# A change to a kernel

A Trainium2 kernel in raw Bass. Each change is traced through the code before it is run; then its result is given, and at the end why.

## The inputs

From the reference program:

~~~python
D_MODEL = 1024
BATCH = 1
SEQ = 2048
DEPTH = 1
CHUNK = 64
Q_BLOCK = 128
N_MEM = 256
EPS = 1e-6
ROPE_THETA = 500000.0
SB_HEADS = 8
SB_HEAD_DIM = D_MODEL // 16
SB_WIDTH = SB_HEADS * SB_HEAD_DIM
DF_HEADS = 4
DF_QK_DIM = D_MODEL // 32
DF_V_DIM = 2 * DF_QK_DIM
DF_WIDTH = DF_HEADS * DF_V_DIM
DF_ROT_DIMS = DF_QK_DIM // 4
MEM_HEADS = 4
MEM_HEAD_DIM = D_MODEL // 16
MEM_WIDTH = MEM_HEADS * MEM_HEAD_DIM
MIX_WIDTH = SB_WIDTH + DF_WIDTH + MEM_WIDTH
PROJ_SIZES = (SB_WIDTH, SB_WIDTH, SB_WIDTH, SB_WIDTH,
              2 * DF_HEADS * DF_QK_DIM, 2 * DF_HEADS * DF_QK_DIM,
              DF_WIDTH, DF_WIDTH,
              MEM_WIDTH, MEM_WIDTH)
PROJ_WIDTH = sum(PROJ_SIZES)
kernel_name = 'hymba_stickbreak_diffattn_memxattn_block'
_drawn_inputs = setup_inputs
def setup_inputs(seed: int = 0) -> dict:
    key = jax.random.key(seed)
    ks = jax.random.split(key, 12)
    f32 = jnp.float32
    x = jax.random.normal(ks[0], (BATCH, SEQ, D_MODEL), f32)
    mem = jax.random.normal(ks[1], (BATCH, N_MEM, D_MODEL), f32)
    offset = jax.random.randint(ks[2], (BATCH, 1), 0, 4096, dtype=jnp.int32)
    positions = (offset + jnp.arange(SEQ, dtype=jnp.int32)[None, :]).astype(jnp.int32)
    w_in = jax.random.normal(ks[3], (DEPTH, D_MODEL, PROJ_WIDTH), f32) * D_MODEL ** -0.5
    w_mem_kv = jax.random.normal(ks[4], (DEPTH, D_MODEL, 2 * MEM_WIDTH), f32) * D_MODEL ** -0.5
    w_out = jax.random.normal(ks[5], (DEPTH, MIX_WIDTH, D_MODEL), f32) * MIX_WIDTH ** -0.5
    g_pre = 1.0 + 0.02 * jax.random.normal(ks[6], (DEPTH, D_MODEL), f32)
    g_post = 1.0 + 0.02 * jax.random.normal(ks[7], (DEPTH, D_MODEL), f32)
    g_mem = 1.0 + 0.02 * jax.random.normal(ks[8], (DEPTH, D_MODEL), f32)
    g_subln = 1.0 + 0.02 * jax.random.normal(ks[9], (DEPTH, DF_V_DIM), f32)
    df_lambda = 0.1 * jax.random.normal(ks[10], (DEPTH, 4, DF_QK_DIM), f32)
    return {'x': x, 'mem': mem, 'positions': positions, 'w_in': w_in, 'w_mem_kv': w_mem_kv,
            'w_out': w_out, 'g_pre': g_pre, 'g_post': g_post, 'g_mem': g_mem,
            'g_subln': g_subln, 'df_lambda': df_lambda}
def setup_inputs(seed=0):
    import zlib
    import numpy as np
    out = dict(_drawn_inputs(seed))
    spreads = {}
    factors = {'g_post': 4.056, 'g_mem': 8.0, 'g_subln': 5.688, 'df_lambda': 4.744}
    for name, (base, spread) in spreads.items():
        noise = np.random.default_rng([zlib.crc32(name.encode()), seed]).standard_normal(out[name].shape)
        drawn = base * np.exp(spread * noise) if base else spread * noise
        out[name] = __import__('jax').numpy.asarray(drawn.astype(out[name].dtype))
    for name, factor in factors.items():
        out[name] = (out[name] * factor).astype(out[name].dtype)
    return out
~~~

## The kernel

This version passes the check below. Parts that the changes do not touch are left out, as marked.

~~~python
from contextlib import ExitStack
import math
import numpy as np
import concourse.bass as bass
from concourse import mybir
F32 = mybir.dt.float32
F32R = mybir.dt.float32r
BF16 = mybir.dt.bfloat16
I32 = mybir.dt.int32
ACT = mybir.ActivationFunctionType
ALU = mybir.AluOpType
AXX = mybir.AxisListType.X
P = 128
D = 1024
S = 2048
DC = D // P
SB = S // P
TQ = 512
NT = S // TQ
NMEM = 256
EPS = 1e-6
HD = 64
SB_H, DF_H, M_H = 8, 4, 4
DQ = 32
V_W = (SB_H + DF_H) * HD
WIDE, NARROW = 256, 128
# ... lines 27 to 34 left out
SB_STEPS = [(t, kb, max(0, kb - 4 * t)) for t in range(NT) for kb in range(4 * t + 4)]
N_ST = len(SB_STEPS)
SB_LAST = {t: max(i for i, s in enumerate(SB_STEPS) if s[0] == t) for t in range(NT)}
Z_BANK = (0, 1, 2, 3, 6)
# ... lines 39 to 42 left out
X_ITEMS = ([("m", 0, n) for n in range(NT)] + [("d", 0, n) for n in range(NT)] + [("m", 1, n) for n in range(NT)]
           + [("d", h, n) for h in (1, 2, 3) for n in range(NT)])
N_X = len(X_ITEMS) // NT
X_SLOT = (-1, -1, 1, 2, 4, 5, 7, 8, 11, 12, 13, 16, 18, 19, 20, 21, 23, 24, 25, 26, 28, 29, 30, 31)
X_AT = {s: [e for e in range(len(X_ITEMS)) if X_SLOT[e] == s] for s in range(-3, 40)}
X_D = [e for e, item in enumerate(X_ITEMS) if item[0] == "d"]
# ... lines 49 to 51 left out
N_SL = DF_H * SB // 2
UNITS = 6
GROUPS = (4, 4, 3, 3, 3)
GROUP_AT = tuple(sum(GROUPS[:g]) for g in range(len(GROUPS)))
N_GR = len(GROUPS)
PAIR = (SB + 1) * P
KEYS = 8 * P
# ... lines 59 to 61 left out
def df_units(s):
    h, big, small = df_pair(s)
    return ([(big, 0, 0, KEYS, m) for m in range(2)] + [(big, KEYS, KEYS, (big + 1) * P - KEYS, m) for m in range(2)]
            + [(small, (big + 1) * P, 0, (small + 1) * P, m) for m in range(2)])
def df_blocks(s, g):
    h, big, small = df_pair(s)
# ... lines 68 to 73 left out
def build(nc, x, mem, positions, w_wide, w_narrow, w_out, g_pre, g_post, g_mem, g_subln,
          df_lambda, const_sq, const_col, out):
    ctx = ExitStack()
    with ctx:
        def sb(name, shape, dt, stack=ctx):
            return stack.enter_context(nc.sbuf_tensor(name, shape, dt))
        def sem(name):
            return ctx.enter_context(nc.semaphore(name))
        def dram(name, shape):
            return nc.dram_tensor(name, shape, F32, kind="Internal").ap()
        v_scr = dram("v_scr", (SB_H + DF_H, S, HD))
        gate_scr = dram("gate_scr", (S, D))
        y_scr = dram("y_scr", (S, D))
        rot_scr = dram("rot_scr", (2, P, S))
        qk_scr = dram("qk_scr", (DF_H, 2, P, S))
        ident = sb("ident", [P, P], F32)
# ... lines 90 to 94 left out
        small = sb("small", [P, 256], F32)
        invf = small[:, 0:1]
        lam = small[:, 1:2]
        qk_scale = sb("qk_scale", [P, 1], F32)
        w_raw = sb("w_raw", [P, DC * WIDE], F32)
        with ExitStack() as a:
            p2 = sb("p2", [P, 2, PAIR], F32, a)
# ... lines 102 to 107 stand in the diff
        ring = sb("ring", [P, 6, TQ], F32)
        v1 = sb("v1", [P, SB, HD + 1], F32)
        acc = sb("acc", [P, 2, 4, HD], F32)
        ps = ctx.enter_context(nc.psum_tensor("ps", [P, 8, 512], F32))
        with ExitStack() as first:
            ht_hi = sb("ht_hi", [P, DC, S], F32R, first)
            ht_lo = sb("ht_lo", [P, DC, S], F32R, first)
# ... lines 115 to 119 left out
            with ExitStack() as a:
                ang = sb("ang", [P, S], F32, a)
                turns = sb("turns", [P, S], F32, a)
                red = sb("red", [P, S], F32, a)
                trig = sb("trig", [P, S], F32, a)
            with ExitStack() as a:
                sb_s = sb("sb_s", [P, S], F32R, a)
                sb_ma = sb("sb_ma", [P, S], F32R, a)
                sb_mb = sb("sb_mb", [P, S], F32R, a)
                sp_hi = sb("sp_hi", [P, 4, TQ], F32R, a)
# ... lines 130 to 139 left out
        with ExitStack() as last:
            wo_hi = sb("wo_hi", [P, DC, D], F32R, last)
            wo_lo = sb("wo_lo", [P, DC, D], F32R, last)
            with ExitStack() as a:
                df_q = sb("df_q", [P, 2, 2, S], F32R, a)
                df_k = sb("df_k", [P, 2, 2, S], F32R, a)
# ... lines 146 to 152 left out
            ob = sb("ob", [P, 2, D], F32, last)
            gpost_b = sb("gpost_b", [P, D], F32, last)
        mem_x, mem_h, mem_g = (ring[:, 2 * i:2 * i + 2, :].rearrange("p a b -> p (a b)") for i in range(3))
        gsub_b = small[:, 64:128]
        lam_in = small[:, 128:256]
        def w_hi(cols, dc):
            return w_hl[:, dc * cols:(dc + 1) * cols]
        def w_lo(cols, dc):
            return w_hl[:, (DC + dc) * cols:(DC + dc + 1) * cols]
        def raw(cols, dc):
            return w_raw[:, dc * cols:(dc + 1) * cols]
        spare = w_hl[:, 2 * DC * NARROW:].rearrange("p (a u n) -> p a u n", a=2, u=2)
# ... lines 165 to 178 stand in the diff
            return small[:, 8 + 8 * k + 4 * u:8 + 8 * k + 4 * u + n]
        const_in, const_ok = sem("const_in"), sem("const_ok")
        x_in = [sem("x_in0"), sem("x_in1")]
        x_sq, x_var, x_ln, x_y0, x_nr, h_rows = (sem(n) for n in ("x_sq", "x_var", "x_ln", "x_y0", "x_nr", "h_rows"))
        ht_ps, ht_hi_ok, ht_lo_ok = sem("ht_ps"), sem("ht_hi_ok"), sem("ht_lo_ok")
        w_raw_in, w_hi_ok, w_lo_ok, w_free = sem("w_raw_in"), sem("w_hi_ok"), sem("w_lo_ok"), sem("w_free")
        vg_ps, vg_ok, vg_e, vg_ch = sem("vg_ps"), sem("vg_ok"), sem("vg_e"), sem("vg_ch")
        vg_out = [sem("vg_out0"), sem("vg_out1")]
        pos_in, trig_ch, trig_val, trig_out = sem("pos_in"), sem("trig_ch"), sem("trig_val"), sem("trig_out")
        sp_ps, sp_act, sp_dve = sem("sp_ps"), sem("sp_act"), sem("sp_dve")
        sb_z, sb_e, sb_ln, sb_sp, sb_hi, sb_lo, sb_cum, sb_w, sb_o, sb_acc, sb_ch = (
            sem("sb_" + n) for n in ("z", "e", "ln", "sp", "hi", "lo", "cum", "w", "o", "acc", "ch"))
        sb_zero = sem("sb_zero")
        sb_v, sb_yout = [sem("sb_v0"), sem("sb_v1")], [sem("sb_yout0"), sem("sb_yout1")]
        mm_in, mm_sq, mm_ch, mm_ln, mm_y0, mm_h, mm_ps, mm_hi, mm_lo, mm_kv, mm_ka, mm_kd = (
            sem("mm_" + n) for n in ("in", "sq", "ch", "ln", "y0", "h", "ps", "hi", "lo", "kv", "ka", "kd"))
        x_pj, m_qhi, m_qlo = sem("x_pj"), sem("m_qhi"), sem("m_qlo")
        m_s, m_mx, m_nm, m_p, m_t, m_pt, m_o, m_rc, m_y = (
            sem("m_" + n) for n in ("s", "mx", "nm", "p", "t", "pt", "o", "rc", "y"))
        m_yout = [sem("m_yout0"), sem("m_yout1")]
# ... lines 199 to 211 stand in the diff
        o_in, o_xr, o_out = ([sem(f"o_{n}{u}") for u in range(2)] for n in ("in", "xr", "out"))
        o_yg, o_tps, o_thi, o_tlo, o_ps, o_sq, o_ch, o_var, o_ln, o_y0, o_nr, o_n, o_fin = (
            sem("o_" + n) for n in ("yg", "tps", "thi", "tlo", "ps", "sq", "ch", "var", "ln", "y0", "nr", "n", "fin"))
        block = ctx.enter_context(nc.Block())
        y_rows = y_scr.rearrange("(t j p) n -> t p j n", j=4, p=P)
# ... lines 217 to 219 left out
        def _(sp):
# ... lines 221 to 223 left out
            sp.dma_start(small[:, 0:1], const_col).then_inc(const_in, 16)
            sp.dma_start(gpre_b[:], g_pre.broadcast_to((P, D))).then_inc(const_in, 16)
            sp.dma_start(gsub_b, g_subln.broadcast_to((P, HD))).then_inc(const_in, 16)
            sp.dma_start(lam_in, df_lambda.broadcast_to((P, 4 * DQ))).then_inc(const_in, 16)
# ... lines 228 to 288 left out
            sp.dma_start(mem_g, g_mem.broadcast_to((P, D))).then_inc(mm_in, 16)
# ... lines 290 to 295 left out
            def load_cos_sin(f):
# ... lines 297 to 299 left out
                n = X_ITEMS[X_D[f]][2]
                for q, dst in enumerate((cos_c, sin_c)):
                    sp.dma_start(dst, rot_scr[q, :, n * TQ:(n + 1) * TQ]).then_inc(df_cs, 16)
            def store_qk(f):
                _, h, n = X_ITEMS[X_D[f]]
                cols = slice(n * TQ, (n + 1) * TQ)
                sp.wait_ge(df_hi, f + 1)
                sp.dma_start(qk_scr[h, 0, :, cols], hi_tmp[:, f % 2, :].bitcast(F32)).then_inc(qk_out[f % 2], 16)
# ... lines 308 to 321 stand in the diff
            load_cos_sin(0)
            for slot in range(N_MT + 4):
                if slot - 1 in X_SPLIT and X_SPLIT[slot - 1] + 1 < N_X:
                    k = X_SPLIT[slot - 1] + 1
                    sp.wait_ge(w_lo_ok, (C_X + k) * DC)
                    sp.dma_start(w_raw_n, w_narrow[C_X + k - C_SB]).then_inc(w_raw_in, 16)
                i = slot - 3
                if 0 <= i < N_MT:
                    sp.wait_ge(m_y, i + 1)
# ... lines 331 to 333 left out
                for e in X_AT[slot - 2]:
                    if e in X_D:
                        f = X_D.index(e)
                        if f + 1 < len(X_D):
                            load_cos_sin(f + 1)
                        store_qk(f)
            for u in range(2):
# ... lines 341 to 348 stand in the diff
                if k >= 2:
                    sp.wait_ge(wo_lo_ok, k - 1)
                sp.dma_start(w_raw[:, (k % 2) * D:(k % 2 + 1) * D], w_out[k * P:(k + 1) * P, :]).then_inc(wo_in[k % 2], 16)
            for k in range(2):
                load_wo(k)
            for s in range(N_SL + 6):
                if s - 2 in WO_SLOT and WO_SLOT[s - 2] + 2 < DC:
                    load_wo(WO_SLOT[s - 2] + 2)
                if s >= 6 and s % 2 == 0:
                    b = (s - 6) // 2
                    sp.wait_ge(df_yok, b + 1)
                    for r4 in range(4):
                        h, *rows = df_pair(2 * b + r4 // 2)
                        qb = rows[r4 % 2]
                        sp.dma_start(y_scr[qb * P:(qb + 1) * P, (SB_H + h) * HD:(SB_H + h + 1) * HD],
                                     acc[:, b % 2, r4, :]).then_inc(df_yout[b % 2], 16)
                h = (s - 3) // 8 - 1
                if s >= 11 and s % 8 == 3 and h + 2 < DF_H:
                    sp.wait_ge(df_z, (h + 1) * 8 * UNITS)
                    load_qk(h + 2)
                    sp.wait_ge(df_o, (h + 1) * 8 * N_GR)
# ... lines 370 to 397 left out
        def _(pe):
            pe.wait_ge(const_ok, 6)
            def transposes(t, u, free):
                pe.wait_ge(h_rows, t + 1)
                for dc in range(DC):
                    if dc % 4 == 0 and free is not None:
                        pe.wait_ge(ht_lo_ok, free + (dc // 4 + 1))
                    mm = pe.transpose(ps[:, 2 * u + dc // 4, (dc % 4) * P:(dc % 4 + 1) * P],
# ... lines 406 to 413 left out
            with pe.Fori(0, N_V + N_G) as c:
                for b in range(8):
                    pe.wait_ge(vg_ok, c * 8 + (b + 1))
                    for r in range(2):
                        s = (2 * b + r) * P
                        dst = ps[:, b, r * WIDE:(r + 1) * WIDE]
                        for dc in range(DC):
# ... lines 421 to 424 left out
                            mm = pe.matmul(dst, ht_lo[:, dc, s:s + P], w_hi(WIDE, dc), start=False, stop=(dc == DC - 1))
# ... lines 426 to 428 left out
            def project(c, n, bank, done, part=None):
                for dc in range(DC) if part is None else range(2 * part, 2 * part + 2):
# ... lines 431 to 435 left out
                    mm = pe.matmul(ps[:, bank, :], w_lo(NARROW, dc), ht_hi[:, dc, cols], start=False, stop=(dc == DC - 1))
# ... lines 437 to 440 left out
            def sb_scores(h, i):
                t, kb, j0 = SB_STEPS[i % N_ST]
# ... lines 443 to 452 left out
                mm = pe.matmul(z, sb_s[:, kb * P:(kb + 1) * P], sb_mb[:, cols], start=False, stop=True)
                if diag:
                    mm = pe.matmul(ps[:, Z_BANK[i % 5], j0 * P:(j0 + 1) * P], ident_b[:], sb_mask[:], start=False, stop=True,
                                   skip_group_check=True)
                mm.then_inc(sb_z, 1)
            def sb_sums(h, i):
                j0 = SB_STEPS[i % N_ST][2]
                pe.wait_ge(sb_lo, h * N_ST + (i + 1))
                for part in (sp_hi, ring_r):
                    mm = pe.matmul(ps[:, Z_BANK[i % 5], j0 * P:TQ], negtri[:], part[:, i % 4, j0 * P:TQ], start=False, stop=True,
                                   skip_group_check=True)
                mm.then_inc(sb_cum, 1)
            def sb_values(h, i):
                t, kb, j0 = SB_STEPS[i % N_ST]
# ... lines 467 to 472 left out
                for j in range(j0, 4):
                    mm = pe.matmul(ps[:, 4 + i % 2, j * (HD + 1):(j + 1) * (HD + 1)], ring[:, 4 + i % 2, j * P:(j + 1) * P],
# ... lines 475 to 504 left out
            for b in range(2):
                pe.wait_ge(mm_h, b + 1)
                for dc in range(DC):
                    if dc % 4 == 0 and b == 1:
                        pe.wait_ge(mm_lo, dc // 4 + 1)
                    mm = pe.transpose(ps[:, dc // 4, (dc % 4) * P:(dc % 4 + 1) * P], mem_h[:, dc * P:(dc + 1) * P], ident[:])
                mm.then_inc(mm_ps, 1)
            pe.wait_ge(mm_lo, 4)
            for k in range(4):
# ... lines 514 to 516 left out
                for dc in range(DC):
                    pe.wait_ge(w_lo_ok, (C_MK + k) * DC + dc + 1)
                    for b in range(2 if k >= 2 else 1):
                        first, end = dc == 0, dc == DC - 1
                        if k < 2:
                            dst, rows = ps[:, 2 + k, 0:NMEM], slice(0, NMEM)
                            pe.matmul(dst, w_hi(NARROW, dc), mt_hi[:, dc, rows], start=first, stop=False)
                            pe.matmul(dst, w_hi(NARROW, dc), mt_lo[:, dc, rows], start=False, stop=False)
                            mm = pe.matmul(dst, w_lo(NARROW, dc), mt_hi[:, dc, rows], start=False, stop=end)
                        else:
                            dst, rows = ps[:, 2 * k + b, 0:P], slice(b * P, (b + 1) * P)
                            pe.matmul(dst, mt_hi[:, dc, rows], w_hi(NARROW, dc), start=first, stop=False)
                            pe.matmul(dst, mt_hi[:, dc, rows], w_lo(NARROW, dc), start=False, stop=False)
                            mm = pe.matmul(dst, mt_lo[:, dc, rows], w_hi(NARROW, dc), start=False, stop=end)
# ... lines 531 to 533 left out
            def x_project(e):
                kind, k, n = X_ITEMS[e]
                if e:
                    before = sum(x < e for x in X_D)
                    if e - 1 in X_D:
                        pe.wait_ge(df_t2, before)
                    else:
                        pe.wait_ge(m_qlo, e - before)
                project(C_X + e // NT, n, 7, x_pj)
            def x_exchange(f):
                pe.wait_ge(df_x, f + 1)
                pe.matmul(ps[:, 7, :], rotperm[:], ring[:, X_SRC, :], start=True, stop=True).then_inc(df_px, 1)
            pe.wait_ge(mm_ka, 4)
            for e in X_AT[-1]:
                x_project(e)
            for i in range(N_MT + 2):
                if i < N_MT:
                    p, qb = i // SB, i % SB
                    if qb % 4 == 0:
                        pe.wait_ge(m_qlo, i // 4 + 1)
                    pe.wait_ge(m_p, max(0, i - 1))
                    cols = slice(qb * P, (qb + 1) * P)
                    for a in range(2):
                        dst, half = ps[:, 2 * (i % 2) + a, 0:NMEM], slice(a * HD, (a + 1) * HD)
                        pe.matmul(dst, qm_hi[half, cols], km_hi[half, p, :], start=True, stop=False)
# ... lines 559 to 567 stand in the diff
                    pe.wait_ge(m_p, k + 1)
# ... lines 569 to 576 stand in the diff
                    pe.wait_ge(m_y, k)
                    pe.wait_ge(m_pt, k + 1)
                    for a in range(2):
                        for b in range(2):
                            mm = pe.matmul(ps[:, 6, a * HD:(a + 1) * HD],
# ... lines 582 to 593 stand in the diff
                    w = min(TQ, keys - g * TQ)
                    mm = pe.matmul(ps[:, 2 * (j % 3) + g, 0:w], df_q[0:3 * DQ, u, m, row * P:(row + 1) * P],
                                   df_k[0:3 * DQ, u, m, first + g * TQ:first + g * TQ + w], start=True, stop=True)
                if first + keys == (row + 1) * P:
                    mm = pe.matmul(ps[:, 2 * (j % 3) + g, w - P:w], ident_b[:], df_mask_qk[:], start=False, stop=True,
                                   skip_group_check=True)
                mm.then_inc(df_z, 1)
            def wait_evac(G):
                if G % N_GR in EVAC_ACT:
                    pe.wait_ge(df_at_a, evacs(G + 1, True))
                else:
                    pe.wait_ge(df_at_d, evacs(G + 1, False))
            def df_turn(s, g):
                G = s * N_GR + g
                first = GROUP_AT[g]
# ... lines 609 to 615 stand in the diff
                mm.then_inc(df_t, 1)
            def df_values(s, g):
                G = s * N_GR + g
                h = df_pair(s)[0]
                if g == 0 and s % 8 == 0:
                    pe.wait_ge(df_v[h % 2], 16 * (h // 2 + 1))
                if g == 0 and s % 2 == 0:
# ... lines 623 to 636 stand in the diff
                    if j < N_GR and 0 <= G < N_SL * N_GR:
                        df_values(G // N_GR, G % N_GR)
            def out_transposes(t, u, free):
                pe.wait_ge(o_yg, t + 1)
                for dc in range(DC):
                    if dc % 4 == 0 and free is not None:
                        pe.wait_ge(o_tlo, free + (dc // 4 + 1))
                    mm = pe.transpose(ps[:, 2 * u + dc // 4, (dc % 4) * P:(dc % 4 + 1) * P],
                                      yb[:, u, dc * P:(dc + 1) * P], ident[:])
                mm.then_inc(o_tps, 1)
            def out_products(t, u, free):
                pe.wait_ge(o_tlo, t * 2 + 2)
                for g in range(2):
                    if free is not None:
                        pe.wait_ge(o_n, free + (g + 1))
                    dst, cols = ps[:, 4 + 2 * u + g, :], slice(g * 512, (g + 1) * 512)
                    for dc in range(DC):
                        pe.matmul(dst, yt_hi[:, u, dc, :], wo_hi[:, dc, cols], start=(dc == 0), stop=False)
                        pe.matmul(dst, yt_hi[:, u, dc, :], wo_lo[:, dc, cols], start=False, stop=False)
                        mm = pe.matmul(dst, yt_lo[:, u, dc, :], wo_hi[:, dc, cols], start=False, stop=(dc == DC - 1))
                    mm.then_inc(o_ps, 1)
            pe.wait_ge(df_r, N_SL // 2)
# ... lines 659 to 672 left out
        def _(act):
# ... lines 674 to 760 left out
            def sb_stack_hi(h, n, k):
                cols = slice(n % NT * TQ, (n % NT + 1) * TQ)
                act.wait_ge(sp_ps, h * NT + (n + 1))
                dst, src, scale = ((sb_ma[0:HD, cols], ps[0:HD, 7, :], HD ** -0.5), (sb_s[HD:P, cols], ps[HD:P, 7, :], 1.0),
# ... lines 765 to 807 left out
            for k in range(4):
# ... lines 809 to 811 left out
                if k < 2:
                    nc.scalar.activation(km_hi[:, k, :], ps[:, 2 + k, 0:NMEM], ACT.Copy).then_inc(mm_ka, 1)
                else:
                    nc.scalar.activation(vm[:, :, (k - 2) * P:(k - 1) * P], ps[:, 2 * k:2 * k + 2, 0:P], ACT.Copy).then_inc(mm_ka, 1)
            def x_move(e):
                kind, k, n = X_ITEMS[e]
                act.wait_ge(x_pj, e + 1)
                if kind == "m":
                    if k:
                        act.wait_ge(m_s, 4 * n + 4)
                    nc.scalar.activation(qm_hi[:, n * TQ:(n + 1) * TQ], ps[:, 7, :], ACT.Copy, scale=HD ** -0.5).then_inc(m_qhi, 1)
                    return
                f = X_D.index(e)
# ... lines 825 to 828 left out
                nc.scalar.activation(ring[:, X_SRC, :], ps[:, 7, :], ACT.Copy, scale=qk_scale[:]).then_inc(df_x, 1)
            def x_hi(f):
                act.wait_ge(df_x2, f + 1)
                if f >= 2:
                    act.wait_ge(qk_out[f % 2], 32 * (f // 2))
                nc.scalar.activation(hi_tmp[:, f % 2, :], ring[:, X_SUM, :], ACT.Copy).then_inc(df_hi, 1)
# ... lines 835 to 856 stand in the diff
                    for dc in range(DC):
                        split_hi(C_X + X_SPLIT[i], NARROW, dc, (x_pj, NT * X_SPLIT[i]))
            def df_exp(s, j):
                row, at0, first, keys, m = df_units(s)[j]
                if s >= 3 and j == 0:
                    act.wait_ge(df_t, (s - 2) * N_GR)
# ... lines 863 to 865 left out
                dst = (p2 if m else p1)[:, s % (3 - m), at0:at0 + keys]
                bias, total = df_stat(s, (0, 2, 18)[j // 2] + m), df_stat(s, (10, 12, 22)[j // 2] + m)
                nc.scalar.activation(dst, df_ps(j)[:, 0:keys], ACT.Exp, bias=bias, scale=-1.0, accum_out=total).then_inc(df_e, 1)
            def df_rescale(s):
                act.wait_ge(df_ds, s + 1)
                nc.scalar.activation(df_stat(s, 8, 2), df_stat(s, 6, 2), ACT.Exp).then_inc(df_s0, 1)
            def df_weigh(s, part):
                h, big, small = df_pair(s)
                first, end = ((0, KEYS), (KEYS, (big + 1) * P), ((big + 1) * P, PAIR))[part]
                act.wait_ge(df_kap, s + 1)
                x = p2[:, s % 2, first:end]
                nc.scalar.activation(x, x, ACT.Copy, scale=df_stat(s, (28, 26, 27)[part])).then_inc(df_p2s, 1)
            def df_evac(s, g):
                G = s * N_GR + g
                w = GROUPS[g] * P
                act.wait_ge(df_t, G + 1)
                if G >= 3:
                    act.wait_ge(df_o, G - 2)
# ... lines 884 to 894 stand in the diff
            act.wait_ge(m_y, N_MT)
            for s in range(N_SL + 6):
# ... lines 897 to 912 stand in the diff
                    act.wait_ge(wo_in[k % 2], 16 * (k // 2 + 1))
                    nc.scalar.activation(wo_hi[:, k, :], w_raw[:, (k % 2) * D:(k % 2 + 1) * D], ACT.Copy).then_inc(wo_hi_ok, 1)
            def out_hi(t, u, free):
                act.wait_ge(o_tps, t + 1)
                if free is not None:
                    act.wait_ge(o_ps, free)
                for g in range(2):
                    nc.scalar.activation(yt_hi[:, u, 4 * g:4 * g + 4, :],
                                         ps[:, 2 * u + g, :].rearrange("p (c s) -> p c s", c=4), ACT.Copy).then_inc(o_thi, 1)
            def out_square(t, u, free):
                if free is not None:
                    act.wait_ge(o_out[u], free)
                    act.wait_ge(o_fin, t - 1)
                for g in range(2):
                    act.wait_ge(o_ps, t * 2 + (g + 1))
                    nc.scalar.activation(ob[:, u, g * 512:(g + 1) * 512], ps[:, 4 + 2 * u + g, :], ACT.Square,
                                         accum_out=col(g, u)).then_inc(o_sq, 1)
                rsqrt_of(col(2, u), col(3, u), col(4, u), o_var, t + 1, o_ln, o_y0)
# ... lines 931 to 943 left out
        def _(dve):
# ... lines 945 to 1051 left out
            def sb_add(h, i):
                t, kb, j0 = SB_STEPS[i]
# ... lines 1054 to 1114 left out
            def x_lo(e):
                _, k, n = X_ITEMS[e]
                g = k * NT + n
                cols = slice(n * TQ, (n + 1) * TQ)
                dve.wait_ge(m_qhi, g + 1)
                nc.vector.scalar_tensor_tensor(out=qm_lo[:, cols], in0=ps[:, 7, :], scalar=HD ** -0.5,
                                               in1=qm_hi[:, cols].bitcast(F32), op0=ALU.mult, op1=ALU.subtract).then_inc(m_qlo, 1)
            def x_cosine(f):
# ... lines 1123 to 1127 left out
                nc.vector.tensor_tensor(ring[:, X_SUM, :], ring[:, X_SRC, :], cos_c, ALU.mult).then_inc(df_t1, 1)
            def x_rotate(f):
                dve.wait_ge(df_px, f + 1)
                dve.wait_ge(df_t1, f + 1)
                nc.vector.tensor_tensor(ring[:, X_SRC, :], ps[:, 7, :], sin_c, ALU.mult).then_inc(df_t2, 1)
                dve.wait_ge(df_t2, f + 1)
                nc.vector.tensor_tensor(ring[:, X_SUM, :], ring[:, X_SUM, :], ring[:, X_SRC, :], ALU.add).then_inc(df_x2, 1)
            for e in X_AT[-1]:
                x_lo(e)
# ... lines 1137 to 1159 stand in the diff
                    else:
                        x_lo(e)
                if i in X_SPLIT:
                    for dc in range(DC):
                        split_lo(C_X + X_SPLIT[i], NARROW, dc)
            def df_min(s, j):
                row, _, first, keys, m = df_units(s)[j]
# ... lines 1167 to 1170 left out
                dst = df_stat(s, (0, 4, 18)[j // 2] + m)
                if j // 2 != 1:
                    nc.vector.tensor_reduce(dst, df_ps(j)[:, 0:keys], AXX, ALU.min).then_inc(df_mn, 1)
                    return
                nc.vector.tensor_reduce(dst, df_ps(j)[:, 0:keys], AXX, ALU.min).then_inc(df_b, 1)
                dve.wait_ge(df_b, 2 * s + m + 1)
                dve.wait_ge(df_mn, s * UNITS + j)
                nc.vector.tensor_tensor(df_stat(s, 2 + m), dst, df_stat(s, m), ALU.min).then_inc(df_mn, 1)
# ... lines 1179 to 1181 left out
            def df_stats(s):
                dve.wait_ge(df_e, (s + 1) * UNITS)
                dve.wait_ge(df_s0, s + 1)
                n = 5 * s
                nc.vector.tensor_tensor(df_stat(s, 14, 2), df_stat(s, 8, 2), df_stat(s, 10, 2), ALU.mult).then_inc(df_st, 1)
                dve.wait_ge(df_st, n + 1)
# ... lines 1188 to 1195 stand in the diff
                nc.vector.scalar_tensor_tensor(out=df_stat(s, 26, 2), in0=df_stat(s, 16, 2), scalar=lam, in1=d[:, :, 0],
                                               op0=ALU.mult, op1=ALU.mult).then_inc(df_st, 1)
                dve.wait_ge(df_st, n + 5)
                nc.vector.tensor_tensor(df_stat(s, 28), df_stat(s, 26), df_stat(s, 9), ALU.mult).then_inc(df_kap, 1)
            def df_evac(s, g):
                G = s * N_GR + g
                w = GROUPS[g] * P
                dve.wait_ge(df_t, G + 1)
# ... lines 1204 to 1209 stand in the diff
                nc.vector.tensor_reduce(ss, osq[:], AXX, ALU.add).then_inc(df_ss, 1)
                dve.wait_ge(df_st, 5 * (2 * b + 2))
                nc.vector.tensor_tensor(r2, df_rc(b), df_rc(b), ALU.mult).then_inc(df_g, 1)
                dve.wait_ge(df_ss, b + 1)
                dve.wait_ge(df_g, 2 * b + 1)
                nc.vector.tensor_tensor(ss, ss, r2, ALU.mult).then_inc(df_g, 1)
                dve.wait_ge(df_g, 2 * b + 2)
                nc.vector.tensor_scalar(var, ss, 1.0 / HD, EPS, ALU.mult, ALU.add).then_inc(df_var, 1)
            def df_norm(b):
                f = df_tmp(0, 4)
                dve.wait_ge(df_y0, b + 1)
                newton(df_tmp(4, 4), df_tmp(12, 4), df_tmp(16, 4), df_tmp(20, 4), df_nr, 4 * b)
                nc.vector.tensor_tensor(f, df_tmp(20, 4), df_rc(b), ALU.mult).then_inc(df_f, 1)
                dve.wait_ge(df_f, b + 1)
                if b >= 2:
                    dve.wait_ge(df_yout[b % 2], 64 * (b // 2))
                a = acc[:, b % 2]
                nc.vector.tensor_tensor(a, osb[:, b % 2], f.unsqueeze(2).broadcast_to((P, 4, HD)), ALU.mult).then_inc(df_r, 1)
                dve.wait_ge(df_r, b + 1)
                nc.vector.tensor_tensor(a, a, gsub_b.unsqueeze(1).broadcast_to((P, 4, HD)), ALU.mult).then_inc(df_yok, 1)
            for q in range(2):
                dve.wait_ge(m_yout[q], 16 * N_MT // 2)
            for s in range(N_SL + 6):
                for j in range(UNITS):
                    if s < N_SL:
                        df_min(s, j)
                    if j == 0 and 1 <= s <= N_SL:
# ... lines 1237 to 1247 stand in the diff
                    nc.vector.tensor_tensor(wo_lo[:, k, :], w_raw[:, (k % 2) * D:(k % 2 + 1) * D], wo_hi[:, k, :].bitcast(F32),
                                            ALU.subtract).then_inc(wo_lo_ok, 1)
            def out_gate(t, u, value):
                dve.wait_ge(o_in[u], value)
                nc.vector.tensor_tensor(yb[:, u, :], yb[:, u, :], gb[:, u, :], ALU.mult).then_inc(o_yg, 1)
# ... lines 1253 to 1257 left out
            def out_norm(t, u, value):
                dve.wait_ge(o_sq, t * 2 + 2)
                nc.vector.tensor_tensor(col(5, u), col(0, u), col(1, u), ALU.add).then_inc(o_ch, 1)
                dve.wait_ge(o_ch, t + 1)
                nc.vector.tensor_scalar(col(2, u), col(5, u), 1.0 / D, EPS, ALU.mult, ALU.add).then_inc(o_var, 1)
                dve.wait_ge(o_y0, t + 1)
                newton(col(2, u), col(4, u), col(5, u), small[:, 4 + u:5 + u], o_nr, t * 4)
                for g in range(2):
                    cols = slice(g * 512, (g + 1) * 512)
                    nc.vector.scalar_tensor_tensor(out=ob[:, u, cols], in0=ps[:, 4 + 2 * u + g, :], scalar=small[:, 4 + u:5 + u],
                                                   in1=gpost_b[:, cols], op0=ALU.mult, op1=ALU.mult).then_inc(o_n, 1)
# ... lines 1269 to 1290 left out
        def _(pool):
# ... lines 1292 to 1305 left out
            for s in range(N_SL):
                h, big, small = df_pair(s)
# ... lines 1308 to 1318 left out
def kernel(x, mem, positions, w_in, w_mem_kv, w_out, g_pre, g_post, g_mem, g_subln, df_lambda):
# ... lines 1320 to 1326 left out
    part, at = {}, 0
    for name, n in zip(names, sizes):
        part[name] = w[:, at:at + n]
# ... lines 1330 to 1369 left out
~~~

## The check

Each version is built for the chip and then run in the instruction-level simulator with its race detector on. The run must end, and the outputs must be finite and agree with the reference within bounds. A version can fail by a data race, a semaphore race, a deadlock, NaN or inf, wrong values, a read of memory that it has not written, or a refusal by the build. The simulator fills memory that was never written with NaN and refuses most reads of bytes that still belong to an earlier tile. The race detector takes semaphore waits and drains, with what follows from them, as order. Queue order serves between TensorE's matmuls and transposes, except in the row-tile case below; on another engine it does not order a compute instruction's write after an earlier compute instruction's read, whatever the distance. It also counts as data races, when nothing orders them, two engines on one PSUM bank and 32-partition quadrant, reads included; two matmuls from different row tiles of one tiling mode into one bank and quadrant; and two Pool instructions in which different Q7 cores both read or both write the same 16 partitions, the cores being counted from each operand's start partition. A wait on an engine's compute instruction covers its earlier compute instructions. Most reads of SBUF or PSUM bytes last written under another tensor's name are refused, padding included.

## Change 1, to the kernel above

~~~diff
--- before.py
+++ after.py
@@ -102,6 +102,7 @@
             at = sb("at", [P, 3, TQ], F32, a)
             osb = sb("osb", [P, 2, 4, HD], F32, a)
             osq = sb("osq", [P, 4, HD], F32, a)
+            ots = sb("ots", [HD, TQ], F32, a)
         w_hl = sb("w_hl", [P, 2 * DC * WIDE], F32R)
         with ExitStack() as a:
             ring_r = sb("ring_r", [P, 6, TQ], F32R, a)
@@ -165,14 +166,16 @@
         hi_tmp, lo_tmp = spare[:, 0], spare[:, 1]
         X_SUM, X_SRC = 4, 5
         psf = ps[:].rearrange("p b n -> p (b n)")
+        def m_col(k, i):
+            return small[:, 8 + 8 * k + 2 * (i % 4):10 + 8 * k + 2 * (i % 4)]
         def df_ps(j):
             return psf[:, (j % 3) * KEYS:(j % 3 + 1) * KEYS]
         def df_stat(s, k, n=1):
             return small[:, 128 + 32 * (s % 2) + k:128 + 32 * (s % 2) + k + n]
         def df_rc(b):
-            return small[:, 192 + 4 * (b % 2):196 + 4 * (b % 2)]
+            return small[:, 192 + 4 * (b % 3):196 + 4 * (b % 3)]
         def df_tmp(k, n):
-            return small[:, 200 + k:200 + k + n]
+            return small[:, 208 + k:208 + k + n]
         cos_c = w_raw[:, DC * NARROW:DC * NARROW + TQ]
         sin_c = w_raw[:, DC * NARROW + TQ:DC * NARROW + 2 * TQ]
         def col(k, u, n=1):
@@ -199,13 +202,14 @@
         df_cs, df_x, df_px, df_t1, df_t2, df_x2, df_hi, df_lo, df_scale = (
             sem("df_" + n) for n in ("cs", "x", "px", "t1", "t2", "x2", "hi", "lo", "scale"))
         qk_out = [sem("qk_out0"), sem("qk_out1")]
-        df_in, df_v, df_yout = ([sem(f"df_{n}{u}") for u in range(2)] for n in ("in", "v", "yout"))
+        df_v, df_yout = ([sem(f"df_{n}{u}") for u in range(2)] for n in ("v", "yout"))
+        df_in = [[sem(f"df_in{u}_{part}") for part in range(3)] for u in range(2)]
         df_z, df_mn, df_b, df_ds, df_e, df_s0, df_st, df_kap = (
             sem("df_" + n) for n in ("z", "mn", "b", "ds", "e", "s0", "st", "kap"))
         df_p1s, df_p2s, df_a, df_t, df_at_a, df_at_d, df_o = (
             sem("df_" + n) for n in ("p1s", "p2s", "a", "t", "at_a", "at_d", "o"))
-        df_oc, df_sq, df_ss, df_f, df_var, df_ln, df_y0, df_nr, df_r, df_g, df_yok = (
-            sem("df_" + n) for n in ("oc", "sq", "ss", "f", "var", "ln", "y0", "nr", "r", "g", "yok"))
+        df_oc, df_ot, df_ob, df_sq, df_ss, df_f, df_var, df_ln, df_y0, df_nr, df_r, df_g, df_yok = (
+            sem("df_" + n) for n in ("oc", "ot", "ob", "sq", "ss", "f", "var", "ln", "y0", "nr", "r", "g", "yok"))
         pool_go = sem("pool_go")
         lam_ch, lam_e = sem("lam_ch"), sem("lam_e")
         wo_in, wo_hi_ok, wo_lo_ok, gpost_in = [sem("wo_in0"), sem("wo_in1")], sem("wo_hi_ok"), sem("wo_lo_ok"), sem("gpost_in")
@@ -308,14 +312,13 @@
                 sp.wait_ge(df_lo, f + 1)
                 sp.dma_start(qk_scr[h, 1, :, cols], lo_tmp[:, f % 2, :].bitcast(F32)).then_inc(qk_out[f % 2], 16)
             def load_qk(h):
-                u = h % 2
-                for n in range(NT):
-                    cols = slice(n * TQ, (n + 1) * TQ)
-                    for dst, row, parts in ((df_k, 2 * DQ, (0, 1, 0)), (df_q, 0, (0, 0, 1))):
-                        for r, part in enumerate(parts):
-                            sp.dma_start(dst[r * DQ:(r + 1) * DQ, u, :, cols].bitcast(F32),
-                                         qk_scr[h, part, row:row + 2 * DQ, cols].rearrange("(m p) s -> p m s", m=2)
-                                         ).then_inc(df_in[u], 16)
+                u, half = h % 2, S // 2
+                for part, dst, row, first in ((0, df_k, 2 * DQ, 0), (0, df_q, 0, half), (1, df_k, 2 * DQ, half), (2, df_q, 0, 0)):
+                    cols = slice(first, first + half)
+                    for r, hl in enumerate((0, 1, 0) if dst is df_k else (0, 0, 1)):
+                        sp.dma_start(dst[r * DQ:(r + 1) * DQ, u, :, cols].bitcast(F32),
+                                     qk_scr[h, hl, row:row + 2 * DQ, cols].rearrange("(m p) s -> p m s", m=2)
+                                     ).then_inc(df_in[u][part], 16)
             def load_df_v(h):
                 dst = v2[:] if h % 2 else v1[:, :, 0:HD]
                 sp.dma_start(dst, v_rows[h + SB_H]).then_inc(df_v[h % 2], 16)
@@ -341,8 +344,8 @@
                 sp.wait_ge(qk_out[u], 32 * len(X_D) // 2)
             sp.wait_ge(x_pj, len(X_ITEMS))
             sp.wait_ge(m_y, N_MT)
+            load_qk(0)
             load_df_v(0)
-            load_qk(0)
             load_df_v(1)
             load_qk(1)
             def load_wo(k):
@@ -559,9 +562,6 @@
                         pe.matmul(dst, qm_hi[half, cols], km_lo[half, p, :], start=False, stop=False)
                         mm = pe.matmul(dst, qm_lo[half, cols], km_hi[half, p, :], start=False, stop=True)
                     mm.then_inc(m_s, 1)
-                for e in X_AT[i - 1]:
-                    if e in X_D:
-                        x_exchange(X_D.index(e))
                 if 1 <= i <= N_MT:
                     k = i - 1
                     pe.wait_ge(m_pt, max(0, k - 1))
@@ -569,8 +569,6 @@
                     for ab in range(4):
                         mm = pe.transpose(ps[:, 4 + k % 2, ab * P:(ab + 1) * P], ring[:, k % 2, ab * P:(ab + 1) * P], ident[:])
                     mm.then_inc(m_t, 1)
-                for e in X_AT[i]:
-                    x_project(e)
                 if i >= 2:
                     k = i - 2
                     p = k // SB
@@ -582,12 +580,17 @@
                                            ring[:, 2 + k % 2, (2 * a + b) * P:(2 * a + b + 1) * P],
                                            vm[:, b, (2 * p + a) * HD:(2 * p + a + 1) * HD], start=(b == 0), stop=(b == 1))
                     mm.then_inc(m_o, 1)
+                for e in X_AT[i - 1]:
+                    if e in X_D:
+                        x_exchange(X_D.index(e))
+                for e in X_AT[i]:
+                    x_project(e)
             def df_scores(s, j):
                 row, _, first, keys, m = df_units(s)[j]
                 u = df_pair(s)[0] % 2
                 U = s * UNITS + j
-                if j == 0 and s % 8 == 0:
-                    pe.wait_ge(df_in[u], 16 * 6 * NT * (s // 16 + 1))
+                if s % 8 == 0 and j % 2 == 0:
+                    pe.wait_ge(df_in[u][j // 2], (96, 48, 48)[j // 2] * (s // 16 + 1))
                 if U >= 3:
                     pe.wait_ge(df_e, U - 2)
                 for g in range(-(-keys // TQ)):
@@ -609,7 +612,9 @@
                 big = df_pair(s)[1] + 1
                 end = first + GROUPS[g]
                 pe.wait_ge(df_a, 3 * s + (1 if end <= 8 else 2 if end <= big else 3))
-                if G:
+                if g == 0 and s >= 3 and s % 2:
+                    pe.wait_ge(df_ob, (s - 1) // 2)
+                elif G:
                     wait_evac(G - 1)
                 for n in range(GROUPS[g]):
                     mm = pe.transpose(ps[:, 6, n * P:(n + 1) * P], p1[:, s % 3, (first + n) * P:(first + n + 1) * P], ident[:])
@@ -623,14 +628,22 @@
                     pe.wait_ge(df_oc, s // 2)
                 wait_evac(G)
                 for n, (r, row, kb) in enumerate(df_blocks(s, g)):
-                    o0 = (2 * (s % 2) + r) * HD
+                    o0 = (2 * (s % 2) + r) * P
                     v = v2[:, kb, :] if h % 2 else v1[:, kb, 0:HD]
-                    mm = pe.matmul(ps[:, 7, o0:o0 + HD], at[:, G % 3, n * P:(n + 1) * P], v, start=(kb == 0), stop=(kb == row))
+                    mm = pe.matmul(ps[0:HD, 7, o0:o0 + P], v, at[:, G % 3, n * P:(n + 1) * P], start=(kb == 0), stop=(kb == row))
                 mm.then_inc(df_o, 1)
-            for s in range(N_SL + 3):
+            def df_turn_back(b):
+                pe.wait_ge(df_oc, b + 1)
+                wait_evac((2 * b + 3) * N_GR - 1 if 2 * b + 3 <= N_SL else N_SL * N_GR - 1)
+                for r4 in range(4):
+                    mm = pe.transpose(ps[:, 6, r4 * HD:(r4 + 1) * HD], ots[:, r4 * P:(r4 + 1) * P], ident[0:HD, 0:HD])
+                mm.then_inc(df_ot, 1)
+            for s in range(N_SL + 4):
                 for j in range(UNITS):
                     if s < N_SL:
                         df_scores(s, j)
+                    if j == 5 and s >= 4 and s % 2 == 0:
+                        df_turn_back(s // 2 - 2)
                     if j < N_GR and 2 <= s < N_SL + 2:
                         df_turn(s - 2, j)
                     G = (s - 2) * N_GR + j - 1
@@ -835,22 +848,22 @@
             for e in X_AT[-1]:
                 x_move(e)
             for i in range(N_MT + 3):
-                for e in X_AT[i - 1] if i else []:
-                    if e in X_D:
-                        x_hi(X_D.index(e))
                 if i < N_MT:
                     act.wait_ge(m_nm, i + 1)
                     act.wait_ge(m_t, max(0, i - 1))
-                    act.wait_ge(m_y, max(0, i - 1))
+                    act.wait_ge(m_y, max(0, i - 3))
                     for a in range(2):
                         e = nc.scalar.activation(ring[:, i % 2, a * NMEM:(a + 1) * NMEM], ps[:, 2 * (i % 2) + a, 0:NMEM],
-                                                 ACT.Exp, bias=col(1, i % 2, 2)[:, a:a + 1], accum_out=col(2, i % 2, 2)[:, a:a + 1])
+                                                 ACT.Exp, bias=m_col(1, i)[:, a:a + 1], accum_out=m_col(2, i)[:, a:a + 1])
                     e.then_inc(m_p, 1)
                 if 1 <= i <= N_MT:
                     k = i - 1
                     act.wait_ge(m_t, k + 1)
                     act.wait_ge(m_o, max(0, k - 1))
                     nc.scalar.activation(ring[:, 2 + k % 2, :], ps[:, 4 + k % 2, :], ACT.Copy).then_inc(m_pt, 1)
+                for e in X_AT[i - 1] if i else []:
+                    if e in X_D:
+                        x_hi(X_D.index(e))
                 for e in X_AT[i]:
                     x_move(e)
                 if i in X_SPLIT:
@@ -884,11 +897,11 @@
                 nc.scalar.activation(at[:, G % 3, 0:w], ps[:, 6, 0:w], ACT.Copy).then_inc(df_at_a, 1)
             def df_take(b):
                 act.wait_ge(df_o, 2 * N_GR * (b + 1))
-                if b >= 2:
-                    act.wait_ge(df_r, b - 1)
-                nc.scalar.activation(osb[:, b % 2], ps[:, 7, 0:4 * HD].rearrange("p (j d) -> p j d", j=4), ACT.Copy).then_inc(df_oc, 1)
+                if b:
+                    act.wait_ge(df_ot, b)
+                nc.scalar.activation(ots[:], ps[0:HD, 7, :], ACT.Copy).then_inc(df_oc, 1)
             def df_square(b):
-                act.wait_ge(df_oc, b + 1)
+                act.wait_ge(df_ob, b + 1)
                 if b:
                     act.wait_ge(df_ss, b)
                 nc.scalar.activation(osq[:], osb[:, b % 2], ACT.Square).then_inc(df_sq, 1)
@@ -897,16 +910,16 @@
                 for j in range(UNITS):
                     if s < N_SL:
                         df_exp(s, j)
-                    if j < 2 and s >= 4 and s % 2 == 0 and s < N_SL + 4:
-                        (df_take, df_square)[j](s // 2 - 2)
+                    if j == 0 and 4 <= s < N_SL + 4 + s % 2:
+                        (df_square if s % 2 else df_take)((s - s % 2) // 2 - 2)
                     if j == 3 and s < N_SL:
                         df_rescale(s)
                     if j in (0, 1, 3) and 1 <= s <= N_SL:
                         df_weigh(s - 1, (0, 1, None, 2)[j])
                     if j in EVAC_ACT and 2 <= s < N_SL + 2:
                         df_evac(s - 2, j)
-                    if j == 3 and s >= 4 and s % 2 == 0 and s < N_SL + 4:
-                        b = s // 2 - 2
+                    if j == 3 and s >= 5 and s % 2 and s < N_SL + 5:
+                        b = (s - 5) // 2
                         rsqrt_of(df_tmp(4, 4), df_tmp(8, 4), df_tmp(12, 4), df_var, b + 1, df_ln, df_y0)
                 if s in WO_SLOT:
                     k = WO_SLOT[s]
@@ -1137,23 +1150,23 @@
             for i in range(N_MT + 3):
                 if i < N_MT:
                     dve.wait_ge(m_s, i + 1)
-                    nc.vector.tensor_reduce(col(0, i % 2, 2), ps[:, 2 * (i % 2):2 * (i % 2) + 2, 0:NMEM], AXX, ALU.max).then_inc(m_mx, 1)
+                    nc.vector.tensor_reduce(m_col(0, i), ps[:, 2 * (i % 2):2 * (i % 2) + 2, 0:NMEM], AXX, ALU.max).then_inc(m_mx, 1)
                     dve.wait_ge(m_mx, i + 1)
-                    dve.wait_ge(m_p, max(0, i - 1))
-                    nc.vector.tensor_scalar(col(1, i % 2, 2), col(0, i % 2, 2), -1.0, None, ALU.mult).then_inc(m_nm, 1)
-                for e in X_AT[i - 1] if i else []:
-                    if e in X_D:
-                        x_rotate(X_D.index(e))
+                    dve.wait_ge(m_p, max(0, i - 3))
+                    nc.vector.tensor_scalar(m_col(1, i), m_col(0, i), -1.0, None, ALU.mult).then_inc(m_nm, 1)
                 if 2 <= i < N_MT + 2:
                     k = i - 2
                     dve.wait_ge(m_o, k + 1)
                     if k >= 2:
                         dve.wait_ge(m_yout[k % 2], 16 * (k // 2))
-                    nc.vector.reciprocal(col(3, k % 2, 2), col(2, k % 2, 2)).then_inc(m_rc, 1)
+                    nc.vector.reciprocal(m_col(3, k), m_col(2, k)).then_inc(m_rc, 1)
                     dve.wait_ge(m_rc, k + 1)
                     nc.vector.tensor_tensor(acc[:, k % 2, 0:2, :],
                                             ps[:, 6, 0:2 * HD].rearrange("p (a d) -> p a d", a=2),
-                                            col(3, k % 2, 2).unsqueeze(2).broadcast_to((P, 2, HD)), ALU.mult).then_inc(m_y, 1)
+                                            m_col(3, k).unsqueeze(2).broadcast_to((P, 2, HD)), ALU.mult).then_inc(m_y, 1)
+                for e in X_AT[i - 1] if i else []:
+                    if e in X_D:
+                        x_rotate(X_D.index(e))
                 for e in X_AT[i]:
                     if e in X_D:
                         x_cosine(X_D.index(e))
@@ -1188,8 +1201,8 @@
                 nc.vector.tensor_tensor(df_stat(s, 20, 2), df_stat(s, 14, 2), df_stat(s, 12, 2), ALU.add).then_inc(df_st, 1)
                 dve.wait_ge(df_st, n + 2)
                 d = df_stat(s, 20, 4).rearrange("p (r m) -> p r m", r=2)
-                if s % 2 == 0 and s >= 4:
-                    dve.wait_ge(df_f, s // 2 - 1)
+                if s % 2 == 0 and s >= 6:
+                    dve.wait_ge(df_f, s // 2 - 2)
                 nc.vector.reciprocal(df_stat(s, 16, 2), d[:, :, 1]).then_inc(df_st, 1)
                 nc.vector.reciprocal(df_rc(s // 2)[:, 2 * (s % 2):2 * (s % 2) + 2], d[:, :, 0]).then_inc(df_st, 1)
                 dve.wait_ge(df_st, n + 4)
@@ -1204,6 +1217,11 @@
                 if G >= 3:
                     dve.wait_ge(df_o, G - 2)
                 nc.vector.tensor_copy(at[:, G % 3, 0:w], ps[:, 6, 0:w]).then_inc(df_at_d, 1)
+            def df_rows(b):
+                dve.wait_ge(df_ot, b + 1)
+                if b >= 2:
+                    dve.wait_ge(df_sq, b - 1)
+                nc.vector.tensor_copy(osb[:, b % 2], ps[:, 6, 0:4 * HD].rearrange("p (j d) -> p j d", j=4)).then_inc(df_ob, 1)
             def df_variance(b):
                 ss, var, r2 = df_tmp(0, 4), df_tmp(4, 4), df_tmp(16, 4)
                 dve.wait_ge(df_sq, b + 1)
@@ -1237,11 +1255,13 @@
                         df_stats(s - 1)
                     if j < N_GR and j not in EVAC_ACT and 2 <= s < N_SL + 2:
                         df_evac(s - 2, j)
-                    if s >= 4 and s % 2 == 0 and s < N_SL + 4:
+                    if 4 <= s < N_SL + 4 and s % 2 == 0 and j == 5:
+                        df_rows(s // 2 - 2)
+                    if 5 <= s < N_SL + 5 and s % 2:
                         if j == 2:
-                            df_variance(s // 2 - 2)
+                            df_variance((s - 5) // 2)
                         if j == 5:
-                            df_norm(s // 2 - 2)
+                            df_norm((s - 5) // 2)
                 if s - 1 in WO_SLOT:
                     k = WO_SLOT[s - 1]
                     dve.wait_ge(wo_hi_ok, k + 1)
~~~

### Trace

1. Hunks in order.
   - `ots` [64, 512] F32 is added after `osq` in the first `a` stack.
   - `m_col(k, i)` gives four slots per quantity in `small`. `df_rc` becomes three slots. `df_tmp` moves from 200 to 208.
   - `df_in` becomes three semaphores per `u`. `df_ot` and `df_ob` are new.
   - `load_qk` is cut into halves by part, and is called before `load_df_v(0)`.
   - Memory phase: `x_exchange`, `x_project` (PE), `x_hi` (ACT) and `x_rotate` (DVE) move later in each trip. Two waits loosen to `i - 3`.
   - `df_scores` waits per part; `df_turn` may wait on `df_ob`.
   - `df_values` swaps its operands and writes `ps[0:64, 7, :]`. `df_turn_back` uses bank 6. `df_take` writes `ots`, and `df_rows` (DVE) writes `osb`.
   - Square, variance, rsqrt and norm move to odd `s`. The `df_stats` guard changes.

2. Does `ots` fit its place? From the stack base: `p2` 2*2176*4 = 17408, `at` 6144, `osb` 2048, `osq` 1024, total 26624 bytes. With `ots` it is 28672. Once that stack has closed, `w_hl` 16384 starts at the same base, then `ring` 12288, so `v1` starts at 28672. `ots` ends exactly where the live `v1` begins, and the peak does not grow. It covers `ring[:, 5]`, which is `X_SRC`. The last X slot is 31, so its `x_rotate` is in DVE trip 32, before `m_y` number 32 in trip 33. ACT executes `act.wait_ge(m_y, N_MT)` before the df loop. Closed.

3. `small` columns. `m_col` covers 8..39. `df_stat` ends at 191, `df_rc` is 192..203, and `df_tmp` is 208..231 (`df_tmp(20, 4)` is last). None overlap. `lam_in` covers columns up to 255 and is an early input. The lines that reduce it are left out, but `df_tmp` already lay over part of it.

4. `load_qk` counts. Part 0 has `df_k` first half and `df_q` second half: 6 DMAs, 96. Parts 1 and 2 have 3 each, 48. This matches `(96, 48, 48)`. Units 0 and 1 need row `big` >= 8 and keys 0..1023, part 0. Units 2 and 3 add keys from 1024, part 1. Units 4 and 5 need row `small` <= 7, part 2, with keys already present. Could head h+2 increments meet head h's wait? SP first waits `df_z` for (h+1)*48, after every such PE wait. The waits are for full totals. Closed. The first load still follows the `qk_out`, `x_pj` and `m_y` waits.

5. Memory phase slots. ACT writes `m_col(2, i)`, last used by step i-4; `m_y` >= i-3 includes the reciprocal of i-4. DVE writes `m_col(1, i)`; `m_p` >= i-3 covers the ACT read of i-4. `m_col(0, i)` is a DVE write after a DVE read: `m_s` i+1 came after PE's `m_p` i-1, after ACT's `m_nm` i-1, so it is ordered. `m_col(3, k)`: `m_o` k+1 follows PE's `m_y` k. The old `m_y` i-1 might have guarded `ring[:, i % 2]` as well; `m_t` i-1 guards that by itself, and the score banks are guarded by PE's `m_p`. Closed.

6. Can the reordering deadlock? Take consecutive slots 4 and 5, trip i = 5. PE: scores(5), turn(4), values(3), exchange(f=0), project(5). values(3) needs `m_pt` 4 from ACT trip 4, and `m_y` 3 from DVE trip 4. DVE in trip 5: reduce, `m_nm`, reciprocal (needs `m_o` 4), `m_y`, then rotate (needs `df_px`). project(5) needs `df_t2` 1, from that rotate. ACT: exp(5), `m_pt` 5 (needs `m_t` 5, before the exchange), `x_hi`, `x_move`. SP, for the cos/sin of f=1, waits `m_y` 4 first, now before the rotate in DVE trip 5. `x_cosine(1)` is last there. No cycle among the printed lines. Some waits in `x_cosine`, `x_move` and `load_cos_sin` are left out. The last exchange is in trip 32, inside `N_MT + 2` = 34.

7. `df_values` shape: stationary `v` [128, 64], moving `at` [128, 128], output [64, 128] at `o0` = 0, 128, 256 or 384: exactly one bank. The start at `kb == 0` clears bits of bank 7, quadrants 0 and 1. The Trainium skill's PSUM page says that only bits clear, not data. Does another group stand open? The row ranges run one after the other (`big` then `small`), so the group cleared is finished. The sum over keys equals the old product transposed.

8. Bank 7 hand-over for b = 0: G = 9 is issued in PE trip 4, j = 0. ACT's take waits `df_o` 10. The next write, G = 10 at j = 1, waits `df_oc` 1. For b = 15: G = 159 at trip 34, j = 0, and ACT takes at s = 34. `ots` is overwritten only after `df_ot` >= b. Closed.

9. `df_turn_back(b)` in trip 2b+4, j = 5. The last use of bank 6 is group 4 of slot 2b+2, G = (2b+3)*5-1, and `wait_evac` names it. For b = 15, 2b+3 = 33 > 32 and it names 159. The next `df_turn` is slot 2b+3, g = 0, which waits `df_ob` (2b+2)/2 = b+1. For slot 3 that is 1; for slot 31, 15; after b = 15 no turn follows. Slot 1 keeps its ordinary wait. The 64-row transposes meet 128-row ones in bank 6 only across these semaphores, so queue order is not relied on. Shapes: input [64, 128], identity [64, 64], output [128, 64], four of them in 256 columns, all F32. The index 2*(s%2)+r is kept.

10. Does the DVE or ACT order close a cycle? DVE trip 4, j = 5: `df_min(4, 5)`, then rows(0), waiting `df_ot`. PE issues scores(4, 5) before the turn back, and group 4's evacuation belongs to j = 4 on either engine. ACT's take is at j = 0. Nothing needed is queued behind rows. Trip 5: ACT squares at j = 0 on `df_ob` 1; DVE variance is at j = 2, ACT rsqrt at j = 3, DVE norm at j = 5. Each wait points to an earlier position.

11. `osb` reuse: rows(b) waits `df_sq` b-1. The DVE read by norm(b-2) is the same engine, where queue order would not serve, but that norm itself executes `dve.wait_ge(df_r, b - 1)`. Ordered. `osq` is guarded by `df_ss`. The `df_rc` slot b%3 was last read by norm(b-3), `df_f` = b-2, which is `s // 2 - 2`. That norm is in trip 2b-1 and the write in trip 2b+1, so there is no self-deadlock. Two slots would have needed norm(b-2), at j = 5 of the same trip; three avoid that.

12. Ends. ACT and DVE loop to 37. Square: s odd below 37, b = 15 at s = 35. Rsqrt and norm the same. SP stores b = 15 at s = 36 on `df_yok` 16. The SP head load at s = 11 follows the wait on norm(2), trip 9; PE needs that head at trip 16. The values of `WO_SLOT` are left out, but the extra lag is one trip. PE's `df_r` 16 precedes the output phase in banks 4..7.

13. Weighing: no fault was found. The riskiest new access is the bank 6 reuse by `df_turn_back`, closed by `wait_evac((2 * b + 3) * N_GR - 1 ...)` before and `pe.wait_ge(df_ob, (s - 1) // 2)` after. The next is `ots` against `v1`, which meet exactly at 28672 bytes. What remains is in left-out waits of the X steps. The forecast is a pass.

Verdict before the run: it passes the check (chance of passing: 88 in 100).

### Result

The version passed the check. It also gave the right result on a Trainium2 chip.

## Why change 1 passed

A near version deadlocked:

~~~text
DeadlockException: Deadlock detected!
simulate(): machine quiescent with 39 timeline(s) still parked — deadlock:
  core 0 I-12266: parked on SemWait { wait: SyncWait { sync_type: semaphore, id: 213, ant_name: Some("df_f"), wait_mode: sem_ge_imm, wait_value: Some(1), wait_reg: None }, receive_overhead_ns: 7 }
  core 0 I-14354: parked on SemWait { wait: SyncWait { sync_type: semaphore, id: 202, ant_name: Some("df_p2s"), wait_mode: sem_ge_imm, wait_value: Some(13), wait_reg: None }, receive_overhead_ns: 8 }
[cut]
~~~

From that version to this one:

~~~diff
--- before.py
+++ after.py
@@ -174,7 +174,7 @@
             return small[:, 128 + 32 * (s % 2) + k:128 + 32 * (s % 2) + k + n]
         def df_rc(b):
-            return small[:, 192 + 4 * (b % 2):196 + 4 * (b % 2)]
+            return small[:, 192 + 4 * (b % 3):196 + 4 * (b % 3)]
         def df_tmp(k, n):
-            return small[:, 200 + k:200 + k + n]
+            return small[:, 208 + k:208 + k + n]
         cos_c = w_raw[:, DC * NARROW:DC * NARROW + TQ]
         sin_c = w_raw[:, DC * NARROW + TQ:DC * NARROW + 2 * TQ]
@@ -1202,6 +1202,6 @@
                 dve.wait_ge(df_st, n + 2)
                 d = df_stat(s, 20, 4).rearrange("p (r m) -> p r m", r=2)
-                if s % 2 == 0 and s >= 4:
-                    dve.wait_ge(df_f, s // 2 - 1)
+                if s % 2 == 0 and s >= 6:
+                    dve.wait_ge(df_f, s // 2 - 2)
                 nc.vector.reciprocal(df_stat(s, 16, 2), d[:, :, 1]).then_inc(df_st, 1)
                 nc.vector.reciprocal(df_rc(s // 2)[:, 2 * (s % 2):2 * (s % 2) + 2], d[:, :, 0]).then_inc(df_st, 1)
~~~

The easiest place to break is the `df_rc` slot after `df_norm` moved one trip later. `df_norm((s - 5) // 2)` puts norm(b) at `j == 5` of DVE trip 2b+5. `df_stats(2b)` runs at `j == 0` of trip 2b+1 and overwrites slot `b % 3`. That slot was last read by norm(b-3), in trip 2b-1. The guard `dve.wait_ge(df_f, s // 2 - 2)` therefore asks for an increment issued two trips earlier, and `df_tmp` at 208 leaves room for the third slot (192..203).

The near version kept `b % 2` and `dve.wait_ge(df_f, s // 2 - 1)` from `s >= 4`. Its `df_stats(4)`, at `j == 0` of trip 5, waits for `df_f` 1, which only norm(0) gives, at `j == 5` of the same trip on the same in-order engine. I-12266, parked on `df_f` value 1, is likely that wait. Slots 0 to 3 give 12 `df_p2s` increments. The 13th is slot 4's first `df_weigh`, which needs `df_kap` 5 from the stuck `df_stats(4)`, so I-14354 is likely a follower. Before the change norm(0) ran in trip 4, so the same guard was met.

The rule comes from the code: a wait must not precede its only producer in one engine's program. The message confirms it.

The trace in hindsight. The forecast was right. Step 11 decided it: it placed norm(b-3) in trip 2b-1, the write in trip 2b+1, and noted that two slots would need norm(b-2) "at j = 5 of the same trip", which is the near version's deadlock. Step 13 ranked the bank 6 reuse as riskiest; that hand-over also recounts as closed. 

Step 6 rested partly on left-out waits in `x_cosine`, `x_move` and `load_cos_sin`; step 4 used the left-out body of `df_pair`, step 2 the left-out `N_MT`, and step 12 left `WO_SLOT` open. The pass settles these for the simulator, and the chip run gave the right result.

To carry over. When a pipeline stage is moved to a later trip of an in-order engine's loop, recompute for each buffer it reads which trip releases the slot. Check that every earlier-placed guard on that same engine waits only for an increment already issued, and add a slot and shift the wait value together.
